# A change to a kernel

A Trainium2 kernel in raw Bass. Each change is traced through the code before it is run; then its result is given, and at the end why.

## The inputs

From the reference program:

~~~python
D_MODEL = 1024
BATCH = 1
SEQ = 512
DEPTH = 2
CTX_LEN = 256
GRID_W = 64
POOL_WINDOWS = (2, 4, 8, 16)
POOL_GROUPS = len(POOL_WINDOWS)
POOL_GROUP_DIM = D_MODEL // 8
POOL_DIM = POOL_GROUPS * POOL_GROUP_DIM
MLA_HEADS = 8
QK_NOPE = 64
QK_ROPE = 32
V_DIM = 64
Q_LORA = D_MODEL // 4
KV_LORA = D_MODEL // 8
QK_DIM = QK_NOPE + QK_ROPE
KV_OFF = POOL_DIM + Q_LORA
MIX_IN = POOL_DIM + Q_LORA + KV_LORA + QK_ROPE
MIX_OUT = POOL_DIM + MLA_HEADS * V_DIM
ROPE_THETA = 10000.0
Q_BLOCK = 128
CONV_WIDTH = 31
N_EXPERTS = 16
EXPERT_FF = D_MODEL
CAPACITY_FACTOR = 2
EPS = 1e-6
N_EVEN = (DEPTH + 1) // 2
N_ODD = DEPTH // 2
kernel_name = "hybrid_pool_mla_conformer_ecmoe_dit"
_drawn_inputs = setup_inputs
def setup_inputs(seed: int = 0) -> dict:
    key = jax.random.key(seed)
    ks = jax.random.split(key, 32)
    nrm = lambda k, shape, s: jax.random.normal(k, shape, jnp.float32) * s
    D, L = D_MODEL, DEPTH
    return {
        "x": nrm(ks[0], (BATCH, SEQ, D), 1.0),
        "c": nrm(ks[1], (BATCH, D), 1.0),
        "ctx": nrm(ks[2], (BATCH, CTX_LEN, D), 1.0),
        "c_ctx": nrm(ks[3], (D,), 1.0),
        "ada_w": nrm(ks[4], (L, D, 6 * D), 0.5 * D ** -0.5),
        "ada_b": nrm(ks[5], (L, 6 * D), 0.02),
        "norm1_g": 1.0 + nrm(ks[6], (L, D), 0.02),
        "norm2_g": 1.0 + nrm(ks[7], (L, D), 0.02),
        "mix_w_in": nrm(ks[8], (N_EVEN, D, MIX_IN), D ** -0.5),
        "pool_w": nrm(ks[9], (N_EVEN, POOL_GROUPS, POOL_GROUP_DIM, POOL_GROUP_DIM), POOL_GROUP_DIM ** -0.5),
        "pool_scale": 1.0 + nrm(ks[10], (N_EVEN, POOL_DIM), 0.1),
        "q_norm_g": 1.0 + nrm(ks[11], (N_EVEN, Q_LORA), 0.02),
        "kv_norm_g": 1.0 + nrm(ks[12], (N_EVEN, KV_LORA), 0.02),
        "w_uq": nrm(ks[13], (N_EVEN, Q_LORA, MLA_HEADS * QK_DIM), Q_LORA ** -0.5),
        "w_ukv": nrm(ks[14], (N_EVEN, KV_LORA, MLA_HEADS * (QK_NOPE + V_DIM)), KV_LORA ** -0.5),
        "mix_w_out": nrm(ks[15], (N_EVEN, MIX_OUT, D), MIX_OUT ** -0.5),
        "conv_w_pw1": nrm(ks[16], (N_ODD, D, 2 * D), D ** -0.5),
        "conv_b_pw1": nrm(ks[17], (N_ODD, 2 * D), 0.02),
        "conv_w_dw": nrm(ks[18], (N_ODD, CONV_WIDTH, D), CONV_WIDTH ** -0.5),
        "conv_b_dw": nrm(ks[19], (N_ODD, D), 0.02),
        "conv_ln_g": 1.0 + nrm(ks[20], (N_ODD, D), 0.02),
        "conv_ln_b": nrm(ks[21], (N_ODD, D), 0.02),
        "conv_w_pw2": nrm(ks[22], (N_ODD, D, D), D ** -0.5),
        "conv_b_pw2": nrm(ks[23], (N_ODD, D), 0.02),
        "router_w": nrm(ks[24], (L, D, N_EXPERTS), D ** -0.5),
        "exp_wg": nrm(ks[25], (L, N_EXPERTS, D, EXPERT_FF), D ** -0.5),
        "exp_wu": nrm(ks[26], (L, N_EXPERTS, D, EXPERT_FF), D ** -0.5),
        "exp_wd": nrm(ks[27], (L, N_EXPERTS, EXPERT_FF, D), EXPERT_FF ** -0.5),
        "final_g": 1.0 + nrm(ks[28], (D,), 0.02),
    }
def setup_inputs(seed=0):
    import zlib
    import numpy as np
    out = dict(_drawn_inputs(seed))
    spreads = {}
    factors = {'ctx': 6.266,
     'c_ctx': 2.984,
     'norm1_g': 8.0,
     'norm2_g': 6.322,
     'q_norm_g': 8.0,
     'kv_norm_g': 8.0,
     'conv_b_pw1': 28.027,
     'conv_b_dw': 26.583,
     'conv_ln_g': 37.239,
     'conv_ln_b': 53.746,
     'conv_b_pw2': 28.82,
     'final_g': 7.479}
    for name, (base, spread) in spreads.items():
        noise = np.random.default_rng([zlib.crc32(name.encode()), seed]).standard_normal(out[name].shape)
        drawn = base * np.exp(spread * noise) if base else spread * noise
        out[name] = __import__('jax').numpy.asarray(drawn.astype(out[name].dtype))
    for name, factor in factors.items():
        out[name] = (out[name] * factor).astype(out[name].dtype)
    return out
~~~

## The kernel

This version passes the check below. Parts that the changes do not touch are left out, as marked.

~~~python
import concourse.bass as bass
import numpy as np
from concourse import mybir
from contextlib import ExitStack
D = 1024
N = 512
NCTX = 256
T = N // 128
CT = NCTX // 128
KT = T + CT
K8 = D // 128
HEADS = 8
# ... lines 13 to 27 left out
EXPERTS = 16
PAIRS = EXPERTS // 2
CAP = 2 * N // EXPERTS
# ... lines 31 to 36 left out
WINDOWS = ((0, 98), (98, 98), (196, 98), (294, 75), (369, 98), (467, 45))
# ... lines 38 to 40 left out
def window_tiles(w):
    first, size = WINDOWS[w]
    lo, hi = max(first - HALO, 0), min(first + size + HALO, N)
# ... lines 44 to 58 left out
def conv_tables():
# ... lines 60 to 62 left out
    def rows(at):
        turn = angle * ((at[:, None] * wave) % 128)
        return np.cos(turn), np.sin(turn)
    tab = np.zeros((128, TAB_WORDS))
    for i, (w, t) in enumerate(WINDOW_PARTS):
        first, size = WINDOWS[w]
        at = t * 128 + np.arange(128) - (first - HALO)
# ... lines 70 to 80 left out
def conditioning(s):
    return [("ada", (2 * s,), "S"), ("ada", (2 * s + 1,), "S"), ("sel", (s, 0), "V"), ("sel", (s, 1), "V")]
def l0_items():
# ... lines 84 to 86 left out
    o += [("zlat", (4,), "V"), ("zlat", (5,), "V"), ("params", (), "V"), ("zpool", (3,), "S"), ("zlat", (0,), "V"),
          ("latT", (4,), "S"), ("zpool", (2,), "S"), ("latT", (5,), "S"), ("zlat", (1,), "V"), ("latT", (0,), "S"),
          ("zpool", (1,), "S"), ("zlat", (2,), "V"), ("latT", (1,), "S"), ("zpool", (0,), "S"), ("zlat", (3,), "V"),
          ("latT", (2,), "S"), ("poolw", (3,), "S"), ("poolw", (2,), "S"), ("poolw", (1,), "S"), ("latT", (3,), "S"),
          ("poolw", (0,), "S")]
    o += [("value", (k,), "VS"[k % 2]) for k in range(KT)]
    for s in range(2, EARLY):
        o += conditioning(s)[2:]
    return o
# ... lines 96 to 115 stand in the diff
    return product_and_route("mix")
def conv_items():
    def pair(kind, i):
        return [(kind, (i, 0), "V"), (kind, (i, 1), "V")]
    def turn(t):
        return [("h1T", (t, 0), "V"), ("h1T", (t, 1), "S")]
    def swish(w):
        return [("lnT", (w, 0), "S"), ("lnT", (w, 1), "S")]
    def glu(t, n):
        return ("pwg", (t, n), "V"), ("pwa", (t, n), "V")
    spec = [("spec", (i, h), "S") for i in range(2) for h in range(2)]
    o = turn(0) + spec
    g, a = glu(0, 0)
    o += [g] + turn(1) + [a] + turn(2)
    g, a = glu(0, 1)
    o += [g, a] + turn(3)
# ... lines 132 to 140 left out
    o += [("pw2", (0, 0), "V")] + swish(3) + pair("inv", 4) + pair("fwd", 5)
    o += [("pw2", (0, 1), "V")] + pair("inv", 5) + swish(4) + [("pw2", (1, 0), "V")] + swish(5)
# ... lines 143 to 147 left out
def place(layer, kind, *args):
    return PLACES[(layer == 1, kind, args)]
# ... lines 150 to 152 left out
def drains(engine, through):
    return sum(e == engine for _, _, e in ITEMS[:through + 1])
# ... lines 155 to 172 left out
def last_use(g):
    name, i = ORDER[g]
    if name == "ada":
        return place(int(i >= 2 * SECTIONS - 2), "ada", i)
    if name == "pw1":
        return place(1, ("pwg", "pwa")[i % 2], T - 1, i // 2)
    return {"mixin": place(0, "zlat", T - 1), "mixout": place(0, "mix", T - 1, i),
            "pw2": place(1, "pw2", T - 1, i)}[name]
class Chain:
    def __init__(self, eng, sem):
        self.eng, self.sem, self.n = eng, sem, 0
    def __call__(self, ins):
        self.n += 1
        ins.then_inc(self.sem, 1)
        self.eng.wait_ge(self.sem, self.n)
def build(nc, x_in, c_in, ctx_in, cctx_in, ada_w, ada_b, norm1_g, norm2_g, mix_w_in, pool_w, pool_scale,
# ... lines 189 to 195 left out
    with stack:
        def sb(name, shape):
            return stack.enter_context(nc.sbuf_tensor(name, shape, fp32))
        def sem(name):
            return stack.enter_context(nc.semaphore(name))
        ring = sb("ring", [128, SLOTS, SLOT_WORDS])
        x = sb("x", [128, T, D])
        xn = sb("xn", [128, T, D])
        hT = sb("hT", [128, K8, N])
        ident = sb("ident", [128, 128])[:, :]
        ones = sb("ones", [128, 128])
        minus_half = sb("minus_half", [128, 1])
        cond_raw = sb("cond_raw", [128, 2, K8])
        cond = sb("cond", [128, K8, 32])
        ada_bias = sb("ada_bias", [128, 2, 6, K8])
        ng = sb("ng", [128, 2, 2, K8])
        cols = sb("cols", [128, 2, 6, 2, K8])
        amp = sb("amp", [128, 2, 2, 2, K8])
        router = sb("router", [128, 2, K8, EXPERTS])
# ... lines 215 to 220 stand in the diff
        vecT = sb("vecT", [128, VEC_ROWS])
        lng, lnb = (vecT[:, i * K8:(i + 1) * K8] for i in range(2))
        pscale, qg, kvg = vecT[:, 16:20], vecT[:, 20:22], vecT[:, 22:23]
        ssq = sb("ssq", [128, 22])
        ms = sb("ms", [128, 22])
        rstd = sb("rstd", [128, 22])
        lat_ssq = sb("lat_ssq", [128, KT, 2])
        lat_ms = sb("lat_ms", [128, KT, 2])
        lat_rstd = sb("lat_rstd", [128, KT, 2])
        ada_rows = sb("ada_rows", [128, 2, N])
        ARENA = 11450
        arena = sb("arena", [128, ARENA])
        def carver(at):
            here = [at]
            def cut(*shape):
# ... lines 236 to 238 left out
                v = arena[:, here[0]:here[0] + words]
                here[0] += words
                assert here[0] <= ARENA, here[0]
# ... lines 242 to 251 left out
        hcT = arena[:, 0:K8 * NCTX].rearrange("p (k n) -> p k n", k=K8)
# ... lines 253 to 259 left out
        maxima, biases, sums, recips = (head_cols[:, i, :] for i in range(4))
# ... lines 261 to 275 left out
        catT = hT
        hT_flat = hT[:, :, :].rearrange("p a b -> p (a b)")
# ... lines 278 to 282 left out
        assert T * N + 2 * LROW <= T * KT * 128
# ... lines 284 to 294 left out
        spare = [cut(SLOT_WORDS), hT[:, :, :].rearrange("p a b -> p (a b)")]
        spare_parts = [xn_flat[:, 2 * D:4 * D], g1_row[:, :], ada_rows[:, :, :].rearrange("p a b -> p (a b)")]
        ROUTE = ARENA - 224
        assert spare[0].offset + SLOT_WORDS <= arena[:, ROUTE:].offset
        cut = carver(ROUTE)
        aff = cut(T, EXPERTS)
        shifted = cut(T, EXPERTS)
# ... lines 302 to 305 left out
        affT = cut(N // 2)
# ... lines 307 to 313 left out
        LISTS = 32 + EXPERTS
        assert token_row.offset + CAP <= token_iota.offset
# ... lines 316 to 319 left out
        pw1_rows = cut(2, D)
        dwb_row = cut(D)
        tab = cut(TAB_WORDS)
        ln_stats = cut(2, 6)
        ln_mv = cut(2)
        ln_ms = cut(1)
        ln_rstd = cut(1)
        assert ln_rstd.offset + 1 <= arena[:, ROUTE:].offset
# ... lines 328 to 333 stand in the diff
        gates_dram = [[nc.dram_tensor(f"gates{l}{s}", (D,), fp32, kind="Internal").ap() for s in (2, 5)]
                      for l in range(2)]
        xn_dram = [nc.dram_tensor(f"xn_rows{i}", (N, D), fp32, kind="Internal").ap() for i in range(2)]
        PS = stack.enter_context(nc.psum_tensor("PS", [128, 8, N], fp32))
# ... lines 338 to 343 stand in the diff
        ctx_arrived = [sem(f"ctx_arrived{t}") for t in range(CT)]
        modulated_v, modulated_s = sem("modulated_v"), sem("modulated_s")
        slot_in = [sem(f"slot_in{q}") for q in range(SLOTS)]
        spare_in = [sem(f"spare_in{i}") for i in range(3)]
        moe_used = sem("moe_used")
        ones_set, cond_ready, filled, drained_v, drained_s = map(
            sem, ("ones_set", "cond_ready", "filled", "drained_v", "drained_s"))
        drained = {"V": drained_v, "S": drained_s}
        v_chain, p_chain = sem("v_chain"), sem("p_chain")
        ssq_ready, rstd_ready, xn_ready, x_updated = map(sem, ("ssq_ready", "rstd_ready", "xn_ready", "x_updated"))
        cols_ready, gates_saved, g1_in, g2_in = map(sem, ("cols_ready", "gates_saved", "g1_in", "g2_in"))
        late_filled, late_rows, late_turned, late_summed, late_added, section_summed = map(
            sem, ("late_filled", "late_rows", "late_turned", "late_summed", "late_added", "section_summed"))
        lat_ssq_ready, lat_rstd_ready = sem("lat_ssq_ready"), sem("lat_rstd_ready")
        q_staged, k_staged, v_staged, q_projected, k_projected, q_nope_done, k_nope_done, q_rope_done = map(
            sem, ("q_staged", "k_staged", "v_staged", "q_projected", "k_projected", "q_nope_done", "k_nope_done",
                  "q_rope_done"))
        max_step, scores_ready, bias_ready, exp_done, recip_done, exp_scaled, pT_ready, pT_drained, o_ready, o_done = map(
            sem, ("max_step", "scores_ready", "bias_ready", "exp_done", "recip_done", "exp_scaled", "pT_ready",
                  "pT_drained", "o_ready", "o_done"))
        odd_keys_set = sem("odd_keys_set")
        aff_exp_done, aff_ready, slots_ready = map(sem, ("aff_exp_done", "aff_ready", "slots_ready"))
        shift_ready, ranked = sem("shift_ready"), sem("ranked")
        xn_saved, iota_set, hot_built, xs_filled, xs_drained_v, xs_drained_s = map(
            sem, ("xn_saved", "iota_set", "hot_built", "xs_filled", "xs_drained_v", "xs_drained_s"))
        rows_in = [sem(f"rows_in{i}") for i in range(2)]
        silu_done, act_done, aT_filled, aT_drained_v, aT_drained_s, y_done, scat_filled, scat_added = map(
            sem, ("silu_done", "act_done", "aT_filled", "aT_drained_v", "aT_drained_s", "y_done", "scat_filled",
                  "scat_added"))
        tables_in, sig_done, ln_stats_done, ln_rstd_done, ln_ready, bias_in, bias_added = map(
            sem, ("tables_in", "sig_done", "ln_stats_done", "ln_rstd_done", "ln_ready", "bias_in", "bias_added"))
        final_in, out_ready, out_done = sem("final_in"), sem("out_ready"), sem("out_done")
# ... lines 376 to 382 left out
        def _(sp):
            sp.dma_start(cond_raw[:, 0, :], column(c_in[0, :])).then_inc(cond_in, 16)
            sp.dma_start(cond_raw[:, 1, :], column(cctx_in)).then_inc(cond_in, 16)
            sp.dma_start(ident, small_tab[:, 0:128]).then_inc(consts_in, 16)
            def slot_free(g):
# ... lines 388 to 396 left out
                else:
                    sp.wait_ge(filled, last_use(before) + 1)
            def load(g, parts):
                assert len(parts) == 1
# ... lines 401 to 427 left out
            assert at == VEC_ROWS
# ... lines 429 to 443 left out
            for l in range(2):
                sp.dma_start(router[:, l, :, :], router_w[l, :, :].rearrange("(p k) e -> p k e", k=K8))                  .then_inc(small_in, 16)
# ... lines 446 to 459 left out
                    sp.dma_start(dst, rows).then_inc(arrived, 16)
                    return
                sp.dma_start(spare_parts[0], rows[:, 0:2 * D]).then_inc(arrived, 16)
                for i in range(2):
                    sp.dma_start(spare_parts[1 + i], rows[:, (2 + i) * D:(3 + i) * D]).then_inc(arrived, 16)
            def spare_free(l, i):
                if i == 0 and l == 0:
                    sp.wait_ge(o_done, HEADS)
# ... lines 468 to 474 stand in the diff
                    sp.wait_ge(drained_v, drains("V", place(l, "sel", SECTIONS - 2 + l, 1)))
                    sp.wait_ge(rows_in[0], 16 * (PAIRS // 2 * l + 1))
            def load_spare(l, n, i):
                load_granule(l, n // 12, n % 12, (*spare, None)[i], spare_in[i])
            def load_slot(l, n):
                g = GRANULE[(f"moe{l}", n)]
                slot_free(g)
                load_granule(l, n // 12, n % 12, slot(g), slot_in[g % SLOTS])
# ... lines 483 to 549 left out
        def _(pe):
# ... lines 551 to 554 left out
            def drained_through(n, engines="VS"):
                for e in engines:
                    if drains(e, n):
                        pe.wait_ge(drained[e], drains(e, n))
# ... lines 559 to 586 left out
            def fill(n):
# ... lines 588 to 590 left out
                if before is not None:
                    e = ITEMS[before][2]
                    pe.wait_ge(drained[e], drains(e, before))
# ... lines 594 to 597 left out
                elif kind == "ada":
# ... lines 599 to 601 left out
                    if b in (0, 2):
                        beside, other = bank_of(n + 1)
                        if other is not None:
                            pe.wait_ge(drained[ITEMS[other][2]], drains(ITEMS[other][2], other))
# ... lines 606 to 619 left out
                elif kind == "sel":
                    drained_through(n - 1, "S")
# ... lines 622 to 637 left out
                elif kind in ("zlat", "zpool"):
                    t = args[0]
                    first = 4 if t < T else 0
                    a, b = (POOL, MIX_IN) if t < T else (POOL + QL, MIX_IN)
                    for i, k in enumerate(range(K8) if t < T else (0, 2, 1, 3, 4, 6, 5, 7)):
# ... lines 643 to 646 left out
                        if t == LAT_ORDER[0] or (kind, t) == ("zpool", T - 1):
                            pe.wait_ge(modulated_v if by_v else modulated_s, first + order + 1)
                        if kind == "zpool":
                            w = slot(G_MIXIN + k // 4)[:, (k % 4) * MIX_IN + t * 128:(k % 4) * MIX_IN + (t + 1) * 128]
                            last = nc.tensor.matmul(B, w, hT[:, k, :], start=i == 0, stop=i == K8 - 1)
                            continue
                        w = slot(G_MIXIN + k // 4)[:, (k % 4) * MIX_IN + a:(k % 4) * MIX_IN + b]
                        h = hT[:, k, t * 128:(t + 1) * 128] if t < T else hcT[:, k, (t - T) * 128:(t - T + 1) * 128]
                        last = nc.tensor.matmul(B[:, 0:b - a], h, w, start=i == 0, stop=i == K8 - 1)
                elif kind == "latT":
                    t = args[0]
                    pe.wait_ge(drained_v, drains("V", place(0, "zlat", t)))
                    if t == LAT_ORDER[0]:
                        pe.wait_ge(drained_v, drains("V", place(0, "params")))
# ... lines 661 to 671 left out
                elif kind == "value":
                    kt = args[0]
                    drained_through(place(0, "latT", 3), "S")
# ... lines 675 to 682 left out
                elif kind in ("hT", "h1T"):
                    t, half = args
                    if kind == "hT":
                        pe.wait_ge(x_updated, 8 * l + 2 * t + 2)
                    else:
                        pe.wait_ge(xn_ready, NORM[("n1", 1)] + t + 1)
                    rows = x if kind == "hT" else xn
                    for i in range(4):
                        last = transpose(B[:, i * 128:(i + 1) * 128], rows[:, t, 4 * half + i::K8])
# ... lines 692 to 703 stand in the diff
                        last = transpose(B[0:EXPERTS, i * 128:(i + 1) * 128], aff[:, 2 * args[0] + i, :])
                elif kind == "slotT":
                    pe.wait_ge(ranked, 1 + l)
                    keep_warm(2)
                    pe.wait_ge(slots_ready, 1 + l)
                    for i, row in enumerate((token_row, gates)):
                        for e in range(2):
                            last = nc.tensor.matmul(B[64 * e:64 * e + 64, i * PAIRS:(i + 1) * PAIRS], row[0:EXPERTS, :],
                                                    ident[0:EXPERTS, e:EXPERTS:2], start=True, stop=True)
# ... lines 713 to 717 left out
                elif kind in ("pwg", "pwa"):
                    t, c = args
                    drained_through(place(1, "h1T", t, 1))
# ... lines 721 to 723 left out
                    for k in range(K8):
                        last = nc.tensor.matmul(B, hT[:, k, t * 128:(t + 1) * 128], w[:, k, :],
                                                start=k == 0, stop=k == K8 - 1)
                elif kind == "fwd":
                    w, h = args
                    tiles = window_tiles(w)
                    pe.wait_ge(drained_v, drains("V", place(1, "pwa", tiles[-1], h)))
# ... lines 731 to 734 left out
                elif kind == "inv":
                    w, h = args
                    size = WINDOWS[w][1]
                    pe.wait_ge(drained_v, drains("V", place(1, "fwd", w, h)))
# ... lines 739 to 748 left out
                elif kind == "pw2":
                    t, half = args
                    wait_granule(G_PW2 + half)
                    ends = [w for w, (first, size) in enumerate(WINDOWS) if first < (t + 1) * 128]
                    pe.wait_ge(drained_s, drains("S", place(1, "lnT", ends[-1], 1)))
                    for k in range(K8):
                        w = slot(G_PW2 + half)[:, k * N:(k + 1) * N]
                        last = nc.tensor.matmul(B, hT[:, k, t * 128:(t + 1) * 128], w, start=k == 0, stop=k == K8 - 1)
                last.then_inc(filled, 1)
# ... lines 758 to 761 left out
            S = [PS[:, 2 * b:2 * b + 2, :].rearrange("p a b -> p (a b)") for b in range(2)]
# ... lines 763 to 773 left out
            def project_keys(j):
# ... lines 775 to 777 left out
                nc.tensor.matmul(S[0][:, 0:512], wk_stage, kvT[:, 0:512], start=True, stop=True)
# ... lines 779 to 790 left out
            def turn(h, qt):
                pe.wait_ge(exp_scaled, 4 * h + qt + 1)
                if not (isinstance(h, int) and h == 0 and qt == 0):
                    pe.wait_ge(pT_drained, 4 * h + qt)
                for k in range(KT):
                    last = transpose(PT[:, k * 128:(k + 1) * 128], exps[:, qt % 2, k * 128:(k + 1) * 128])
                last.then_inc(pT_ready, 1)
# ... lines 798 to 933 left out
            def pair(l, j, odd):
                g = j + PAIRS * l
                first, last_pair = (isinstance(j, int) and j == i for i in (0, PAIRS - 1))
# ... lines 937 to 973 left out
        def _(act_e):
            sc = nc.scalar
            def square(m, source, junk):
                sc.activation(junk, source, ACT.Square, accum_out=ssq[:, m:m + 1]).then_inc(ssq_ready, 1)
# ... lines 978 to 986 left out
            def drain(n):
# ... lines 988 to 990 left out
                if engine == "S":
                    act_e.wait_ge(filled, n + 1)
                    if drains("S", n - 1):
                        act_e.wait_ge(drained_s, drains("S", n - 1))
                if kind == "zlat":
                    t = args[0]
                    act_e.wait_ge(filled, n + 1)
# ... lines 998 to 1000 left out
                    if t < T:
                        sc.activation(lat_junk[:, 0:QL], B[:, 0:QL], ACT.Square, accum_out=lat_ssq[:, t, 0:1])
                        off = QL
                    sc.activation(lat_junk2, B[:, off:off + KVL], ACT.Square, accum_out=lat_ssq[:, t, 1:2])\
# ... lines 1005 to 1012 left out
                if kind == "logit":
                    t = args[0]
                    act_e.wait_ge(drained_v, drains("V", n))
                    sc.activation(shifted[:, t, :], shifted[:, t, :], ACT.Exp, accum_out=aff_cols[:, 1, t:t + 1])\
# ... lines 1017 to 1019 left out
                if kind == "pwg":
                    t, c = args
                    act_e.wait_ge(drained_v, drains("V", n))
                    sig = ada_rows[:, c, :]
                    sc.activation(sig, sig, ACT.Sigmoid).then_inc(sig_done, 1)
                    return
                if kind == "sel" and args in ((2, 1), (SECTIONS - 1, 1)):
                    act_e.wait_ge(drained_v, drains("V", n))
                    save_gate(*((0, 2) if args[0] == 2 else (1, 5)))
                    return
                if kind == "sel" and args == (1, 1):
                    act_e.wait_ge(drained_v, drains("V", n))
                    act_e.wait_ge(drained_s, drains("S", n))
                    for k in (2, 3, 6, 7):
                        sc.activation(hcT[:, k, :], hcT[:, k, :], ACT.Identity, bias=cols[:, 0, 0, 1, k:k + 1],
                                      scale=amp[:, 0, 0, 1, k:k + 1]).then_inc(modulated_s, 1)
                    for k in range(1, K8, 2):
                        sc.activation(hT[:, k, :], hT[:, k, :], ACT.Identity, bias=cols[:, 0, 0, 0, k:k + 1],
                                      scale=amp[:, 0, 0, 0, k:k + 1]).then_inc(modulated_s, 1)
                    return
                if engine != "S":
                    return
                if kind == "ada":
                    last = sc.activation(ada_rows[:, args[0] % 2, :], B, ACT.Copy)
                elif kind == "xT":
                    last = sc.activation(hT[:, args[0], :], B, ACT.Copy)
                elif kind == "cT":
                    k = 2 * args[0]
                    last = sc.activation(hcT[:, k:k + 2, :], B.rearrange("p (k n) -> p k n", k=2), ACT.Copy)
                elif kind == "zpool":
# ... lines 1050 to 1052 left out
                    last = sc.activation(u_padded[:, g % 2, 8:8 + N], B, ACT.Copy)
                elif kind == "latT":
                    t = args[0]
                    act_e.wait_ge(attn_w_in, 16 * 4)
                    if t < T:
                        for i in range(2):
                            sc.activation(qlatT[:, i, t * 128:(t + 1) * 128], B[:, i * 128:(i + 1) * 128], ACT.Copy,
                                          scale=qg[:, i:i + 1])
                    at = (t - T if t >= T else CT + t) * 128
                    sc.activation(kvT[:, at:at + 128], B[:, 256:384], ACT.Copy, scale=kvg[:, 0:1])
                    last = sc.activation(kT[64:128, at:at + 128], B[0:64, 384:512], ACT.Copy)
                elif kind == "poolw":
                    last = sc.activation(catT[:, args[0], :], B, ACT.Copy, scale=pscale[:, args[0]:args[0] + 1])
                elif kind == "value":
                    last = sc.activation(values[:, args[0], :], B, ACT.Copy)
                elif kind in ("hT", "h1T"):
                    t, half = args
                    if kind == "hT":
                        last = sc.activation(hT[:, 4 * half:4 * half + 4, t * 128:(t + 1) * 128],
                                             B.rearrange("p (k n) -> p k n", k=4), ACT.Copy)
                    else:
                        act_e.wait_ge(cols_ready, 1)
                        for i in range(4):
                            k = 4 * half + i
# ... lines 1077 to 1082 stand in the diff
                    i, h = args
                    last = sc.activation(spectra[:, i, h * N:(h + 1) * N], B, ACT.Copy)
                elif kind == "lnT":
                    w, i = args
                    first, size = WINDOWS[w]
                    for q in range(4):
                        k = 4 * i + q
                        last = sc.activation(hT[:, k, first:first + size], B[:, 128 * q:128 * q + size], ACT.Silu,
                                             bias=lnb[:, k:k + 1], scale=lng[:, k:k + 1])
                last.then_inc(drained_s, 1)
            act_e.wait_ge(cond_in, 32)
            for v in range(2):
                sc.activation(cond[:, :, 16 * v:16 * v + 16], cond_raw[:, v, :].unsqueeze(2).to_broadcast([128, K8, 16]),
# ... lines 1096 to 1106 left out
            S = [PS[:, 2 * b:2 * b + 2, :].rearrange("p a b -> p (a b)") for b in range(2)]
            def queries(h):
# ... lines 1109 to 1111 left out
                sc.activation(qT[0:NOPE, :], PS[0:NOPE, 7, :], ACT.Copy).then_inc(q_nope_done, 1)
            def two_keys(j):
# ... lines 1114 to 1116 left out
                for odd in range(2):
                    sc.activation(keys[odd][0:NOPE, :], S[0][64 * odd:64 * odd + NOPE, 0:768], ACT.Copy)\
                      .then_inc(k_nope_done, 1)
            def output(j, odd):
                act_e.wait_ge(o_ready, 2 * j + odd + 1)
                for i in range(2):
                    last = sc.activation(hT_flat[64 * odd:64 * odd + VD, bass.ds(j * N + (4 * N + 256 * i), 256)],
                                         PS[64 * i:64 * i + VD, 6, 0:256], ACT.Copy)
                last.then_inc(o_done, 1)
            def late_rows_out(h, b):
                act_e.wait_ge(late_filled, 2 * h + b + 1)
                sc.activation(ada_rows[:, b, :], PS[:, 7, :], ACT.Copy).then_inc(late_rows, 1)
            def head(j, odd, first, more, late):
                h = 2 * j + odd
                for qt in range(T):
# ... lines 1132 to 1134 left out
                    if not (first and qt < 2):
                        act_e.wait_ge(pT_ready, 4 * h + qt - 1)
                    sc.activation(exps[:, qt % 2, :], S[qt % 2][:, 0:768], ACT.Exp, bias=biases[:, qt:qt + 1],
# ... lines 1138 to 1140 left out
                    if qt == 2 and not first:
# ... lines 1142 to 1144 left out
            def two_heads(j, first=False, more=True):
                head(j, 0, first, True, more)
# ... lines 1147 to 1149 left out
            act_e.wait_ge(drained_s, drains("S", len(L0) - 1))
            sc.activation(kT_odd[64:128, :], kT[64:128, :], ACT.Copy).then_inc(odd_keys_set, 1)
            act_e.wait_ge(filled, place(0, "sel", 3, 1) + 1)
# ... lines 1153 to 1155 left out
            two_heads(0, first=True)
# ... lines 1157 to 1174 left out
            def pair(l, j, more):
                g = j + PAIRS * l
                act_e.wait_ge(moe_used, g * 12 + 4)
                for half in range(2):
                    sc.activation(silu_g[:, half, :], PS[:, half, :], ACT.Silu).then_inc(silu_done, 1)
# ... lines 1180 to 1205 left out
        def _(dve):
            v = nc.vector
            chain = Chain(dve, v_chain)
# ... lines 1209 to 1227 left out
            def residual(l, t, half, B):
# ... lines 1229 to 1232 left out
                dve.wait_ge(drained_v, drains("V", place(l, "pw2" if l else "mix", t, half)))
# ... lines 1234 to 1244 left out
            def choose(l):
                dve.wait_ge(drained_s, drains("S", place(l, "affT", 0)))
                rounds = CAP // 8
                src = affT[0:LISTS, :]
                for r in range(rounds):
# ... lines 1250 to 1256 left out
                    else:
                        v.tensor_copy(far_best[0:EXPERTS, :], best[32:LISTS, ::-1]).then_inc(v_chain, 1)
                    v.max_index(best_at[0:LISTS, 8 * r:8 * r + 8], top, src).then_inc(v_chain, 1)
                    chain.n += 2
                    dve.wait_ge(v_chain, chain.n)
# ... lines 1262 to 1264 left out
                v.tensor_tensor(take, far_best[0:EXPERTS, :], near_best, ALU.is_gt).then_inc(v_chain, 1)
                v.tensor_scalar(far, best_at[32:LISTS, ::-1], float(N // 2), None, ALU.add).then_inc(v_chain, 1)
                v.tensor_copy(to, near_at).then_inc(v_chain, 1)
                v.tensor_tensor(gates[0:EXPERTS, :], far_best[0:EXPERTS, :], near_best, ALU.max).then_inc(v_chain, 1)
                chain.n += 4
                dve.wait_ge(v_chain, chain.n)
                chain(v.tensor_tensor(far, far, to, ALU.subtract))
                chain(v.tensor_tensor(far, far, take, ALU.mult))
                v.tensor_tensor(to, to, far, ALU.add).then_inc(slots_ready, 1)
# ... lines 1274 to 1276 left out
            def early_terms(b, k0, k1):
# ... lines 1278 to 1281 left out
                if (b, k0) == (4, 0):
                    dve.wait_ge(cond_ready, 2)
                    dve.wait_ge(filled, place(0, "sel", 1, 1) + 1)
                for k in range(k0, k1):
# ... lines 1286 to 1288 left out
                    else:
                        dve.wait_ge(early_sum, K8 * (b - 4) + k)
                        v.scalar_tensor_tensor(acc, w, cond[:, k, 0:1], acc, ALU.mult, ALU.add).then_inc(early_sum, 1)
            def window_means(g):
# ... lines 1293 to 1296 left out
                dve.wait_ge(drained_s, drains("S", place(0, "zpool", g)))
# ... lines 1298 to 1312 left out
            def drain(n):
# ... lines 1314 to 1318 left out
                dve.wait_ge(filled, n + 1)
                if n:
                    dve.wait_ge(drained_v, drains("V", n - 1))
                if kind == "params":
                    last = v.tensor_copy(vecT[:, :], B[:, 0:VEC_ROWS])
                elif kind == "sel":
# ... lines 1325 to 1337 left out
                    dve.wait_ge(drained_v, drains("V", n))
                    if s == 1:
                        for i, ks in ((1, (0, 1, 4, 5)), (0, range(0, K8, 2))):
                            for k in ks:
                                part = (hT, hcT)[i][:, k, :]
                                v.tensor_scalar(part, part, amp[:, 0, 0, i, k:k + 1], cols[:, 0, 0, i, k:k + 1],
                                                ALU.mult, ALU.add).then_inc(modulated_v, 1)
# ... lines 1345 to 1350 left out
                elif kind == "zlat":
# ... lines 1352 to 1355 left out
                    if seq >= 2:
                        dve.wait_ge(filled, place(0, "latT", LAT_ORDER[seq - 2]) + 1)
# ... lines 1358 to 1398 left out
                elif kind == "affT":
                    v.tensor_copy(affT[32:LISTS, :], B[0:EXPERTS, 0:N // 2]).then_inc(drained_v, 1)
                    dve.wait_ge(drained_v, drains("V", n))
# ... lines 1402 to 1439 left out
                elif kind == "fwd":
                    w, h = args
                    if w:
                        dve.wait_ge(filled, place(1, "inv", w - 1, h) + 1)
                    else:
                        dve.wait_ge(drained_s, drains("S", place(1, "spec", 1, 1)))
# ... lines 1446 to 1448 left out
                elif kind == "inv":
                    w, h = args
                    size = WINDOWS[w][1]
                    if w >= 2:
                        dve.wait_ge(filled, place(1, "lnT", w - 2, 1) + 1)
# ... lines 1454 to 1456 left out
                    chain(v.tensor_tensor(y[:, h * N:(h + 1) * N], B[0:size, :], dwb_row[0:size, h * N:(h + 1) * N],
                                          ALU.add))
                    v.bn_stats(ln_stats[0:size, h, :], y[:, h * N:(h + 1) * N]).then_inc(drained_v, 1)
                    if h == 1:
                        dve.wait_ge(drained_v, drains("V", n))
# ... lines 1462 to 1464 left out
                        v.tensor_scalar(y, y, ln_mv[0:size, 0:1], ln_rstd[0:size, :], ALU.subtract, ALU.mult)\
# ... lines 1466 to 1481 left out
            S = [PS[:, 2 * b:2 * b + 2, :].rearrange("p a b -> p (a b)") for b in range(2)]
# ... lines 1483 to 1500 left out
            def head(h, first, more, late):
                for qt in range(T):
# ... lines 1503 to 1506 left out
                    if qt == 0 and not first:
                        turned(h - 1, 2)
                    dve.wait_ge(scores_ready, unit + 1)
                    v.reduce_max(maxima[:, qt:qt + 1], S[qt % 2][:, 0:768], AX.X).then_inc(max_step, 1)
# ... lines 1511 to 1516 left out
                    if qt:
                        divide(h, qt - 1)
                    if late and qt == 3:
                        dve.wait_ge(section_summed, h + 1)
                        section_bias(h + EARLY).then_inc(late_added, 1)
                    if qt and not (first and qt < 2):
                        turned(*((h, qt - 2) if qt > 1 else (h - 1, qt + 2)))
                if more:
# ... lines 1525 to 1530 stand in the diff
                head(h, False, True, True)
            head(HEADS - 2, False, True, False)
            head(HEADS - 1, False, False, False)
            turned(HEADS - 1, 2)
            turned(HEADS - 1, 3)
            dve.wait_ge(late_added, LATE)
            chain(amplitude(0, 1))
            fold_router(0)
            for n in range(len(L0), IN_L1):
                drain(n)
            def gathered(l, g):
                dve.wait_ge(xs_filled, g * 2 + 1)
                for k in range(4):
                    last = v.tensor_scalar(xsT[:, k, :], PS[:, 0, k * 128:(k + 1) * 128], amp[:, l, 1, 0, k:k + 1],
                                           cols[:, l, 3, 0, k:k + 1], ALU.mult, ALU.add)
                last.then_inc(xs_drained_v, 1)
            def scattered(g, tiles=range(T)):
                for i in range(2 * tiles[0], 2 * tiles[-1] + 2):
                    dve.wait_ge(scat_filled, g * 8 + i + 1)
                    part = x[:, i // 2, (i % 2) * N:(i % 2 + 1) * N]
                    v.tensor_tensor(part, part, PS[:, 6 + i % 2, :], ALU.add).then_inc(scat_added, 1)
# ... lines 1552 to 1559 left out
            def pair(l, j, first, more):
                g = j + PAIRS * l
                if not first:
# ... lines 1563 to 1588 left out
            dve.wait_ge(drained_v, drains("V", IN_L1 - 1))
# ... lines 1590 to 1594 left out
            dve.wait_ge(drained_v, drains("V", len(ITEMS) - 1))
# ... lines 1596 to 1603 left out
        def _(pool):
            p = nc.gpsimd
            chain = Chain(pool, p_chain)
# ... lines 1607 to 1613 left out
            pool.wait_ge(filled, place(0, "cT", K8 // 2 - 1) + 1)
# ... lines 1615 to 1640 left out
            def stage_two_heads(j):
# ... lines 1642 to 1646 left out
                if isinstance(j, int):
                    pool.wait_ge(drained_v, drains("V", len(L0) - 1))
                    pool.wait_ge(drained_s, drains("S", len(L0) - 1))
# ... lines 1650 to 1656 left out
            def gather_rows(l):
# ... lines 1658 to 1660 left out
                pool.wait_ge(drained_v, drains("V", place(l, "slotT")))
# ... lines 1662 to 1676 left out
            for t in range(T):
                p.tensor_tensor(x[:, t, :], x[:, t, :], bias_row, ALU.add).then_inc(bias_added, 1)
# ... lines 1679 to 1728 left out
    arrays, args = {}, []
# ... lines 1730 to 1736 left out
~~~

## The check

Each version is built for the chip and then run in the instruction-level simulator with its race detector on. The run must end, and the outputs must be finite and agree with the reference within bounds. A version can fail by a data race, a semaphore race, a deadlock, NaN or inf, wrong values, a read of memory that it has not written, or a refusal by the build. The simulator fills memory that was never written with NaN and refuses most reads of bytes that still belong to an earlier tile.

## Change 1, to the kernel above

~~~diff
--- before.py
+++ after.py
@@ -96,20 +96,23 @@
 SUMMED = {("params", ()): ((4, 0, 4),), ("zlat", (0,)): ((4, 4, 8),), ("zlat", (1,)): ((5, 0, 8),),
           ("zlat", (2,)): ((6, 0, 8),), ("zlat", (3,)): ((7, 0, 8),)}
 def product_and_route(kind):
+    def turn(t):
+        return [("hT", (t, 0), "V"), ("hT", (t, 1), "S")]
     o = []
     for t in range(T):
         o += [(kind, (t, 0), "V")]
+        if t:
+            o += turn(t - 1)
+        if t == 1:
+            o += [("shift", (), "V")]
+        if t >= 2:
+            o += [("logit", (t - 2,), "V")]
+        o += [(kind, (t, 1), "V")]
         if t == T - 1:
             o += [("affT", (0,), "S")]
         if t:
-            o += [("hT", (t - 1, 0), "V"), ("hT", (t - 1, 1), "S")]
-        o += [(kind, (t, 1), "V")]
-        if t == 1:
-            o += [("shift", (), "V")]
-        if t:
-            o += [("logit", (t - 1,), "V")]
-    o += [("hT", (T - 1, 0), "V"), ("hT", (T - 1, 1), "S"), ("logit", (T - 1,), "V")]
-    o += [("affT", (1,), "V")]
+            o += [("logT", (t - 1,), "S")]
+    o += turn(T - 1) + [("logit", (T - 2,), "V"), ("logT", (T - 1,), "S"), ("logit", (T - 1,), "V"), ("affT", (1,), "V")]
     ada, sel = (conditioning(EARLY + LATE + (kind == "pw2"))[i:i + 2] for i in (0, 2))
     return o + ada + [("slotT", (), "V")] + sel
 def mix_items():
@@ -215,6 +218,7 @@
         shift_parts = sb("shift_parts", [128, K8, EXPERTS])
         shift_sums = sb("shift_sums", [128, EXPERTS])
         shift_row = sb("shift_row", [128, EXPERTS])
+        picks = sb("picks", [128, EXPERTS])
         ranked_mark = sb("ranked_mark", [128, 1])
         g1_row = sb("g1_row", [128, D])
         g2_row = sb("g2_row", [128, D])
@@ -328,6 +332,9 @@
         assert pw1_rows.offset >= spare[0].offset
         dw_rows = ada_rows[:, :, :].rearrange("p a b -> p (a b)")
         bias_row = y_win[:, 1, :]
+        logits_at = 10900
+        assert ln_rstd.offset + 1 <= logits_at and logits_at + 256 <= ROUTE
+        logit_rows = arena[:, logits_at:logits_at + 256].rearrange("p (a b) -> p a b", a=2)
         best_at = stack.enter_context(nc.sbuf_tensor("best_at", [128, CAP], mybir.dt.uint32))
         token_at = stack.enter_context(nc.sbuf_tensor("token_at", [128, PAIRS], mybir.dt.uint32))
         xs_rows = [xn[:, i, :] for i in range(2)]
@@ -338,6 +345,7 @@
         first_bias_in = sem("first_bias_in")
         edges_in, pads_set, pooled = map(sem, ("edges_in", "pads_set", "pooled"))
         pool_rows_in, early_sum = sem("pool_rows_in"), sem("early_sum")
+        picks_set = sem("picks_set")
         cond_in, consts_in, params_in, small_in, attn_w_in = map(
             sem, ("cond_in", "consts_in", "params_in", "small_in", "attn_w_in"))
         x_arrived = [sem(f"x_arrived{t}") for t in range(T)]
@@ -468,7 +476,7 @@
                 elif i == 0:
                     sp.wait_ge(drained_v, drains("V", place(1, "inv", len(WINDOWS) - 1, 1)))
                 elif i == 1:
-                    sp.wait_ge(filled, place(l, "logit", T - 1) + 1)
+                    sp.wait_ge(filled, place(l, "logT", T - 1) + 1)
                 else:
                     sp.wait_ge(xn_saved, 16 * T * (l + 1))
                     sp.wait_ge(x_updated, 8 * l + 8)
@@ -692,12 +700,19 @@
                 elif kind == "shift":
                     pe.wait_ge(shift_ready, 1 + l)
                     last = nc.tensor.matmul(B[:, 0:EXPERTS], ones[:, :], shift_sums[:, :], start=True, stop=True)
-                elif kind == "logit":
+                elif kind == "logT":
                     t = args[0]
                     drained_through(place(l, "hT", t, 1))
                     for k in range(K8):
-                        last = nc.tensor.matmul(B[:, 0:EXPERTS], hT[:, k, t * 128:(t + 1) * 128],
-                                                router[:, int(l), k, :], start=k == 0, stop=k == K8 - 1)
+                        r = 32 * (k % 4)
+                        first = k - (k % 4 == 3)
+                        last = nc.tensor.matmul(B[r:r + 32, 0:128], router[:, int(l), first:first + 2, :],
+                                                hT[:, k, t * 128:(t + 1) * 128], start=k < 4, stop=k >= 4)
+                elif kind == "logit":
+                    t = args[0]
+                    pe.wait_ge(picks_set, 1)
+                    pe.wait_ge(drained_s, drains("S", place(l, "logT", t)))
+                    last = nc.tensor.matmul(B[:, 0:EXPERTS], logit_rows[:, t % 2, :], picks[:, :], start=True, stop=True)
                 elif kind == "affT":
                     pe.wait_ge(aff_ready, T * l + 2 * args[0] + 2)
                     for i in range(2):
@@ -1077,6 +1092,11 @@
                             last = sc.activation(hT[:, k, t * 128:(t + 1) * 128], B[:, i * 128:(i + 1) * 128],
                                                  ACT.Identity, bias=cols[:, 1, 0, 0, k:k + 1],
                                                  scale=amp[:, 1, 0, 0, k:k + 1])
+                elif kind == "logT":
+                    t = args[0]
+                    if t >= 2:
+                        act_e.wait_ge(filled, place(l, "logit", t - 2) + 1)
+                    last = sc.activation(logit_rows[:, t % 2, :], B[:, 0:128], ACT.Copy)
                 elif kind == "affT":
                     last = sc.activation(affT[0:EXPERTS, :], B[0:EXPERTS, 0:N // 2], ACT.Copy)
                 elif kind == "spec":
@@ -1525,6 +1545,10 @@
                     rotate(h + 1)
                 divide(h, 3)
             dve.wait_ge(small_in, 16 * 6)
+            picked = [ident[:, 32 * i + EXPERTS * (i == 3):32 * i + EXPERTS * (i == 3) + EXPERTS] for i in range(4)]
+            chain(v.tensor_tensor(picks[:, :], picked[0], picked[1], ALU.add))
+            chain(v.tensor_tensor(picks[:, :], picks[:, :], picked[2], ALU.add))
+            v.tensor_tensor(picks[:, :], picks[:, :], picked[3], ALU.add).then_inc(picks_set, 1)
             rotate(0)
             head(0, True, True, True)
             with dve.Fori(1, LATE, 1) as h:
~~~

### Trace

1. Hunks in order.
 - `product_and_route`: new item order. `shift` moves before `(kind, (1, 1))`, a new `logT` item drained by "S" is added per tile, and `logit` moves later.
 - `picks`: a new [128, 16] SBUF tensor.
 - `logit_rows`: arena words 10900 to 11156 as [128, 2, 128], with an assert.
 - `picks_set`: one more semaphore.
 - `spare_free`, `i == 1`: waits on `logT` instead of `logit`.
 - PE: `logT` writes `B[r:r + 32, 0:128]` by router-stationary matmuls; `logit` multiplies `logit_rows` by `picks`.
 - ACT: drains `logT` to `logit_rows`.
 - DVE: three adds build `picks` from `ident`.

2. Order for T = 4:
 - m00, m01
 - m10, hT0 (V, S), shift, m11, logT0
 - m20, hT1, logit0, m21, logT1
 - m30, hT2, logit1, m31, affT0, logT2
 - hT3, logit2, logT3, logit3, affT1, then ada, ada, slotT, sel, sel.

 Each `logT(t)` follows `hT(t, 1)` and each `logit(t)` follows its `logT(t)`. The first three items are still (0,0), (0,1), (1,0), the ones `conv_items` prints for pw2. How its tail joins this list is left out, but the prefix is unchanged, so a slice after three items remains right.

3. Does the new order overwrite `catT = hT` too early? `hT(t - 1)` still follows `(kind, (t, 0))`, and PE waits `x_updated >= 8 * l + 2 * t + 2`. For tile 0 that is 2, after both halves of tile 0. Products of later tiles read other columns. It closes there.

4. Arithmetic of `logT`. For k = 0 to 3, r is 0, 32, 64, 96; `first` is 0, 1, 2, 2. For k = 4 to 7, r repeats and `first` is 4, 5, 6, 6. The stationary operand is [128, 2 × 16], 32 columns. For k%4 < 3 the wanted product is in the first 16 rows of its quadrant; for k = 3 and 7 it is in the second 16, rows 112 to 127. At k = 7 the slice is 6:8, inside `K8`.
 `picked` takes identity columns 0:16, 32:48, 64:80 and, for i = 3, 112:128. So `picks[p, e]` is 1 for p = e, 32+e, 64+e, 112+e. `logit_rows.T @ picks` gives [128 tokens, 16], the sum of all eight k. The unwanted rows are finite and meet zeros. The values are right.

5. Do the four `start=k < 4` matmuls destroy one another's accumulation? The groups are open together in one bank. The Trainium skill's PSUM page states that a first matmul clears written-bits over the bank times only the 32-partition quadrants that it writes, and that groups in different quadrants of one bank are independent. Each group has exactly one quadrant, k = 0 to 3 start them, and k = 4 to 7 add. All 128 rows of columns 0:128 are written before the drain. All eight use the full 128 contraction rows, so no second row tile writes the bank.

6. Is an output at partition 96 legal? The Trainium skill's TensorE page lists start partitions 0/32/64/96 and requires the column tile to match the output's start. Its remark about quadrant 3 concerns `xbus_sel`, not the output. The stationary slice is contiguous over its two free dims. `logit` takes a [128, 128] stationary and a [128, 16] moving operand, both SBUF, with output in one bank.

7. First reads. `picks` is built after `small_in` and before `rotate(0)`. Two adds go through `chain`, which increments `v_chain` and waits, so each in-place read follows a completed write. The third increments `picks_set`, and PE waits for 1 before `logit`. `chain.n` grows with the added increments, so later Python-counted waits move along. The DVE reads `ident`, loaded under `consts_in`. No direct wait is printed. PE uses `ident` in the transposes whose `filled` counts the DVE has waited on while draining L0; PE's own wait on `consts_in` is among omitted lines. The order is therefore transitive through `filled`, if that omitted wait stands where the transposes need it.

8. `logit_rows` writes and reads. ACT waits `filled >= n + 1`, then for t >= 2 `place(l, "logit", t - 2) + 1`: logT2 waits for logit0, logT3 for logit1, the last readers of their halves. PE waits `drained_s` through `logT(t)` before `logit(t)`. In layer 1, logT0's own `filled` wait is past every layer 0 matmul, and PE matmuls complete in order. The ACT `drain` must bind `l`; its opening lines are omitted, so that is not decided by the printed code.

9. Do other arena tenants share words 10900 to 11156? `ROUTE` is 11450 − 224 = 11226, so `aff` and `shifted` are above. The pointed question is `spare[0]`: layer 0 loads it after `o_done`, before any logit, and the new assert does not name it. A granule is 2D + D + D = 4096 words, taking `SLOT_WORDS` as 4096 (the pw2 granule is 8 × 512). `pw1_rows.offset >= spare[0].offset`, and `pw1_rows`, `dwb_row` and the small columns take 3072 + 16 = 3088 words besides `tab`. With halo 15 the windows give 9 parts (tile 0; 0,1; 1,2; 2; 2,3; 3), and at 128 table columns each that is at least 1152 words. As `ln_rstd` must end by 10900, `spare[0]` starts by 6660 and ends by 10756. No overlap under that reading. The carver that places `affT` and its neighbours is omitted; an overlap there is neither shown nor excluded. The value of `ln_rstd.offset` is also not printed.

10. Deadlock. affT0 needs `aff_ready` 2, from logit0 and logit1, both earlier. At the end: ACT drains hT3, then waits for logit2's V drain before its Exp. PE fills logit2 after logT2's S drain, which ACT did earlier. PE then fills logT3 after `drained_through(hT(3, 1))`; ACT drains it, needing only logit1 filled. logit3 waits for that drain, and affT1 for `aff_ready` 4. No cycle. `drains` counts the new S items from `ITEMS`, and ACT's `last.then_inc(drained_s, 1)` increments once per `logT`.

11. `shift` one item earlier. It needs `shift_ready` 1 + l. In layer 0, `fold_router(0)` runs before the DVE drains this tail. The layer 1 call is omitted. `shift` still precedes logT0, so its wait, which formerly stood before the router's first read, still does; the `shift` drain still precedes logit0.

12. The spare load into `hT`. `logit` no longer reads `hT`; the last PE reader is logT3. `filled >= place(l, "logT", T - 1) + 1` covers it and, PE being in order, all earlier readers.

13. Banks. Each fill waits for the drain of the bank's earlier item via `before`. The four extra items shift later places; the bank rule and `keep_warm` are omitted, and no printed line fixes a bank to an item of this tail.

14. Weighing. No printed line yields a certain or possible fault. The riskiest new access is ACT's write of `logit_rows` into a shared arena; the `filled` wait on `logit(t - 2)` closes its reuse, and the assert with the layout sum of step 9 closes the tenants that can be placed. What remains open is the omitted carving and the name `l` in ACT's drain. The forecast is a pass.

Verdict before the run: it passes the check (chance of passing: 77 in 100).

### Result

The version passed the check.

## Why change 1 passed

A near version failed with a data race:

~~~text
PsumBankConflict: PSUM bank conflict (core 0): PE WRITE(PS) and the earlier PE WRITE(PS) both use PSUM bank 5, partitions 0-31, and nothing orders them: the earlier instruction is PE instruction #815 and engine PE is only synchronized with PE instructions through #798. PSUM collision: two Tensor Engine matmuls from different row tiles (stationary operands at SBUF partitions 0 and 32, tiling mode 32x128) write the same PSUM bank quadrant (partitions 0-127 and 0-127) without ordering. The PE array runs different row tiles of one tiling mode concurrently; on trn2 this is NRT error 1004 (PSUM_COLLISION) at 4 or more fp32 columns per matmul and silently wrong sums at 1-2 columns.
[cut]
~~~

From that version to this one:

~~~diff
--- before.py
+++ after.py
@@ -219,4 +219,5 @@
         shift_sums = sb("shift_sums", [128, EXPERTS])
         shift_row = sb("shift_row", [128, EXPERTS])
+        picks = sb("picks", [128, EXPERTS])
         ranked_mark = sb("ranked_mark", [128, 1])
         g1_row = sb("g1_row", [128, D])
@@ -345,4 +346,5 @@
         edges_in, pads_set, pooled = map(sem, ("edges_in", "pads_set", "pooled"))
         pool_rows_in, early_sum = sem("pool_rows_in"), sem("early_sum")
+        picks_set = sem("picks_set")
         cond_in, consts_in, params_in, small_in, attn_w_in = map(
             sem, ("cond_in", "consts_in", "params_in", "small_in", "attn_w_in"))
@@ -704,13 +706,12 @@
                     for k in range(K8):
                         r = 32 * (k % 4)
-                        last = nc.tensor.matmul(B[r:r + EXPERTS, 0:128], router[:, int(l), k, :],
+                        first = k - (k % 4 == 3)
+                        last = nc.tensor.matmul(B[r:r + 32, 0:128], router[:, int(l), first:first + 2, :],
                                                 hT[:, k, t * 128:(t + 1) * 128], start=k < 4, stop=k >= 4)
                 elif kind == "logit":
                     t = args[0]
+                    pe.wait_ge(picks_set, 1)
                     pe.wait_ge(drained_s, drains("S", place(l, "logT", t)))
-                    for i in range(4):
-                        r = 32 * i
-                        last = nc.tensor.matmul(B[:, 0:EXPERTS], logit_rows[r:r + EXPERTS, t % 2, :],
-                                                ident[r:r + EXPERTS, r:r + EXPERTS], start=i == 0, stop=i == 3)
+                    last = nc.tensor.matmul(B[:, 0:EXPERTS], logit_rows[:, t % 2, :], picks[:, :], start=True, stop=True)
                 elif kind == "affT":
                     pe.wait_ge(aff_ready, T * l + 2 * args[0] + 2)
@@ -1545,4 +1546,8 @@
                 divide(h, 3)
             dve.wait_ge(small_in, 16 * 6)
+            picked = [ident[:, 32 * i + EXPERTS * (i == 3):32 * i + EXPERTS * (i == 3) + EXPERTS] for i in range(4)]
+            chain(v.tensor_tensor(picks[:, :], picked[0], picked[1], ALU.add))
+            chain(v.tensor_tensor(picks[:, :], picks[:, :], picked[2], ALU.add))
+            v.tensor_tensor(picks[:, :], picks[:, :], picked[3], ALU.add).then_inc(picks_set, 1)
             rotate(0)
             head(0, True, True, True)
~~~

The easiest place to break was the fold of four quadrant sums into one [tokens, experts] product. The near version did it with four matmuls, `logit_rows[r:r + EXPERTS, t % 2, :]` against `ident[r:r + EXPERTS, r:r + EXPERTS]`, for r = 0, 32, 64, 96. All wrote `B[:, 0:EXPERTS]`, with nothing ordering them. Its message names stationary operands at SBUF partitions 0 and 32 in mode 32x128, both writing partitions 0-127 of bank 5. That fits the i = 0 and i = 1 matmuls of that loop.

The deciding rule stands in the message and on the Trainium skill's PSUM page: different row tiles may not write one bank quadrant at the same time. At 16 columns the message gives error 1004. The two sources agree.

Here one matmul, `logit_rows[:, t % 2, :], picks[:, :], start=True, stop=True`, contracts all 128 partitions, so only one row tile exists. Two lines make that sum valid. `B[r:r + 32, 0:128]` with `first:first + 2` fills every row that ACT copies with a finite product. `picks` holds ones only at rows e, 32+e, 64+e and 112+e, so unwanted rows meet zeros. The `picks_set` wait orders its build before its use. In `logT` the four groups use full-height stationaries and separate output quadrants, which the skill's PSUM page calls independent.

On a chip. No chip run of this version is shown, and a pass in the simulator leaves that open.

The trace in hindsight. The forecast was right. Steps 4 and 5 decided it: the selector arithmetic, and separate quadrants with full contraction rows. Step 5 applied the row-tile rule to `logT` only. Step 6 described the single [128, 128] stationary of `logit` without saying that it avoids row tiles, which is where the near version failed, and step 14 ranked the arena as riskier. Recounted and holding: 9 window parts, 3088 words, 6660 and 10756. Step 9 guessed `SLOT_WORDS` and 128 table columns per part; steps 7, 8, 11 and 13 leaned on left-out lines. The result settles, for the simulator, the name `l` in ACT's drain, the new assert and the omitted carving.

To carry over. When a change sums partial results from several partition quadrants with matmuls into one PSUM bank, check the start partition and height of each stationary operand. Unordered row tiles of one tiling mode that write the same bank quadrant collide, while one full-height contraction needs every row written and zero weights on the unwanted ones.
